# A change to a kernel

A Trainium2 kernel in Tile. Each change is traced through the code before it is run; then its result is given, and at the end why.

## The inputs

From the reference program:

~~~python
D_MODEL = 1024
BATCH = 1
SEQ = 1024
DEPTH = 2
N_EVEN = (DEPTH + 1) // 2
N_ODD = DEPTH // 2
DN_ALPHA = (2.0 * DEPTH) ** 0.25
DN_BETA = (8.0 * DEPTH) ** -0.25
RNN_WIDTH = D_MODEL // 2
RNN_HEADS = 8
RNN_HEAD_DIM = RNN_WIDTH // RNN_HEADS
CONV_WIDTH = 4
RG_C = 8.0
MLA_HEADS = 8
MLA_NOPE = 64
MLA_ROPE = 32
MLA_V = 64
MLA_Q_RANK = D_MODEL // 4
MLA_KV_RANK = D_MODEL // 8
MLA_WIDTH = MLA_HEADS * MLA_V
ROPE_THETA = 10000.0
Q_BLOCK = 128
AB_WIDTH = RNN_WIDTH + MLA_WIDTH
AB_IN = RNN_WIDTH + AB_WIDTH + MLA_Q_RANK + MLA_KV_RANK + MLA_ROPE
SSD_INNER = 2 * D_MODEL
SSD_HEAD_DIM = 64
SSD_HEADS = SSD_INNER // SSD_HEAD_DIM
SSD_GROUPS = 4
SSD_STATE = 128
SSD_CHUNK = 128
SSD_CONV_DIM = SSD_INNER + 2 * SSD_GROUPS * SSD_STATE
SSD_IN = SSD_INNER + SSD_CONV_DIM + SSD_HEADS
DEPTH_2 = 1
HEAD_DIM = 64
W_CONV = D_MODEL // 2
W_ATTN = D_MODEL - W_CONV
N_CONV_GROUPS = W_CONV // HEAD_DIM
N_ATTN_HEADS = W_ATTN // HEAD_DIM
CONV_K = 3
D_FF = 4 * D_MODEL
def setup_inputs(seed=0):
    out = dict(first_inputs(seed))
    for name, value in second_inputs(seed + 1).items():
        if name != "x":
            out[name + "_2"] = value
    return out
def setup_inputs(seed=0):
    import zlib
    import numpy as np
    out = dict(_drawn_inputs(seed))
    spreads = {}
    factors = {'ab_gate_a_b': 8.0,
     'ab_gate_x_b': 8.0,
     'mla_q_norm': 8.0,
     'mla_kv_norm': 8.0,
     'ssd_conv_b': 3.063,
     'g_ple_2': 39.678,
     'ab_conv_b': 2.729}
    for name, (base, spread) in spreads.items():
        noise = np.random.default_rng([zlib.crc32(name.encode()), seed]).standard_normal(out[name].shape)
        drawn = base * np.exp(spread * noise) if base else spread * noise
        out[name] = __import__('jax').numpy.asarray(drawn.astype(out[name].dtype))
    for name, factor in factors.items():
        out[name] = (out[name] * factor).astype(out[name].dtype)
    return out
~~~

## The kernel

This version passes the check below. Parts that the changes do not touch are left out, as marked.

~~~python
import math
from contextlib import ExitStack, contextmanager
import concourse.bass as bass
import concourse.tile as tile
from concourse import mybir
from concourse._compat import with_exitstack
F32 = mybir.dt.float32
F32R = mybir.dt.float32r
I32 = mybir.dt.int32
AF = mybir.ActivationFunctionType
A = mybir.AluOpType
AX = mybir.AxisListType
PSUM = bass.MemoryType.PSUM
T = 1024
D = 1024
HN = 512
NEG = -1.0e30
MARKS = []
OPT = dict(c1=0, DA=3, DC=3, NA=29, PA=8, HA=34,  NB=23, HB=7, SA='g', SC='g', FB=4, NP=11, NH=34, TA=3, TC=3)
ALPHA = 2.0 ** 0.5
MLA_SCALE = 96.0 ** -0.5
SB_SCALE = 64.0 ** -0.5
INV_FREQ = [
# ... lines 24 to 28 left out
VEC = {}
_VN = [("conv_w", 16), ("conv_b", 4), ("ga_b", 4), ("gx_b", 4), ("lam", 4), ("qn", 2), ("kvn", 1),
# ... lines 31 to 37 left out
NVEC = _o
class K:
    def __init__(self, ctx, tc, d, taps, stop):
# ... lines 41 to 44 left out
        self.cp = ctx.enter_context(tc.tile_pool(name="cp", bufs=1))
        self.wp = ctx.enter_context(tc.tile_pool(name="wp", bufs=3))
        self.dp = ctx.enter_context(tc.tile_pool(name="dp", bufs=1, space=bass.MemoryType.DRAM))
        cp = self.cp
        self.vec = cp.tile([128, NVEC], F32, name="vec")
        self.XH = [cp.tile([128, T], F32R, name=f"XH{k}") for k in range(8)]
        self.XL = [cp.tile([128, T], F32R, name=f"XL{k}") for k in range(8)]
        self.uid = 0
    @contextmanager
    def phase(self, ns, nh, nt=2, npv=0, tmp_p=False):
        self.ns, self.nh, self.nt, self.npv, self.tmp_p = ns, nh, nt, npv, tmp_p
        with ExitStack() as c:
            pool = lambda nm, **kw: c.enter_context(self.tc.tile_pool(name=self.nm(nm), bufs=1, reuse_waits="tile", **kw))
            self.ph = pool("ph")
            self.ap = pool("ap")
            self.pp = pool("pp", space=PSUM)
            yield
    def v(self, name, i=0, n=1):
        o, _ = VEC[name]
        return self.vec[:, o + i:o + i + n]
    def mark(self, s):
        MARKS.append((s, self.uid))
    def nm(self, s):
        self.uid += 1
        return f"{s}_{self.uid}"
    def tap(self, name, ap):
        if name in self.taps:
            self.nc.sync.dma_start(self.taps[name], ap)
    def P(self, nm, w=T):
        return self.ap.tile([128, w], F32, tag="P", bufs=self.ns, name=self.nm(nm))
    def R(self, nm):
        return self.ap.tile([128, T], F32R, tag="P", bufs=self.ns, name=self.nm(nm))
    def g(self):
        return self.pp.tile([128, T], F32, tag="g", bufs=2, name=self.nm("g"))
    def t1(self):
        return self.pp.tile([128, HN], F32, tag="t", bufs=self.nt, name=self.nm("t"))
    def u1(self):
        return self.pp.tile([128, HN], F32, tag="u", bufs=4 - self.nt - self.npv, name=self.nm("u"))
    @staticmethod
    def hs(t):
        return [t[:, 0:HN], t[:, HN:T]]
    def prs(self, hi, lo):
        return self.hs(hi), self.hs(lo)
    def pair(self, nm, sb):
        w0 = (2 * sb + 1) * 128
        if sb < 2:
            t = self.P(nm)
            return t[:, 0:w0], t[:, w0:2 * w0 + 128]
        return self.P(nm)[:, 0:w0], self.P(nm)[:, 0:w0 + 128]
    def spsum(self, how, W):
        if W <= HN and how != "g":
            return self.t1() if how == "t" else self.u1()
        return self.g()
    def X(self):
        return [self.prs(hi, lo) for hi, lo in zip(self.XH, self.XL)]
    def weights(self, ap, kt):
        nc = self.nc
        out = []
        for c in range(0, kt, 4):
            n = min(4, kt - c) * 128
            raw = self.wp.tile([128, HN], F32, tag="wr", bufs=3, name=self.nm("wr"))
            hi = self.wp.tile([128, HN], F32R, tag="wh", bufs=3, name=self.nm("wh"))
            lo = self.wp.tile([128, HN], F32R, tag="wl", bufs=3, name=self.nm("wl"))
            nc.sync.dma_start(raw[:, :n], ap[:, c * 128:c * 128 + n])
            nc.scalar.copy(hi[:, :n], raw[:, :n])
            nc.gpsimd.tensor_tensor(lo[:, :n], raw[:, :n], hi[:, :n].bitcast(F32), op=A.subtract)
            for j in range(n // 128):
                out.append((hi[:, j * 128:j * 128 + 128], lo[:, j * 128:j * 128 + 128]))
        return out
    def mm3(self, ps, w, a, start, stop):
        nc = self.nc
        nc.tensor.matmul(ps, w[0], a[0], start=start, stop=False)
        nc.tensor.matmul(ps, w[0], a[1], start=False, stop=False)
        nc.tensor.matmul(ps, w[1], a[0], start=False, stop=stop)
    def gemm(self, ps, w, act, n):
        kt = len(w)
        for k in range(kt):
            self.mm3(ps, w[k], (act[k][0][n], act[k][1][n]), k == 0, k == kt - 1)
    def gemm_full(self, ap, act, kt=None):
        w = self.weights(ap, kt or len(act))
        ps = self.g()
        self.gemm2(ps, w, act)
        return ps
    def halves(self, ws, act):
        out = [self.P("hv") for w in ws]
        for n in range(2):
            for o, w in zip(out, ws):
                ps = self.t1()
                self.gemm(ps, self.weights(w, len(act)), act, n)
                self.nc.scalar.copy(o[:, n * HN:n * HN + HN], ps)
        return out
    def gemm2(self, ps, w, act):
        kt = len(w)
        for k in range(kt):
            for n in range(2):
                s = slice(n * HN, n * HN + HN)
                self.mm3(ps[:, s], w[k], (act[k][0][n], act[k][1][n]), k == 0, k == kt - 1)
    def lo(self, eng, out, src, hi):
        eng.tensor_tensor(out, src, hi.bitcast(F32), op=A.subtract)
    def consts(self):
        nc, cp, d = self.nc, self.cp, self.d
        self.ident = cp.tile([128, 128], F32, name="ident")
        nc.sync.dma_start(self.ident, d["ident"])
        self.ident_r = cp.tile([128, 128], F32R, name="ident_r")
        nc.vector.tensor_copy(self.ident_r, self.ident)
        self.ones = cp.tile([128, 128], F32, name="ones")
        nc.vector.memset(self.ones, 1.0)
    def rstd_from(self, out, ps, scale, eps, times=1.0):
        nc, n = self.nc, out.shape[0]
        nc.scalar.preload_act_table_set("natural_log_exp_and_others")
        nc.scalar.activation(out, ps, AF.Ln, scale=scale, bias=self.eps_ap(eps)[:n])
        nc.scalar.activation(out, out, AF.Exp, scale=-0.5, bias=self.eps_ap(math.log(times))[:n] if times != 1.0 else 0.0)
    def eps_ap(self, eps):
        if not hasattr(self, "_eps"):
            self._eps = {}
        if eps not in self._eps:
            t = self.cp.tile([128, 1], F32, name=self.nm("eps"))
            self.nc.vector.memset(t, eps)
            self._eps[eps] = t
        return self._eps[eps]
    def rope_tables(self):
        nc = self.nc
        R = slice(64, 128)
        pi = self.ap.tile([128, T], I32, tag="P", bufs=self.ns, name="pos_i")
        nc.sync.dma_start(pi[R, :], self.d["pos"].partition_broadcast(64))
        fc = self.ph.tile([128, 2], F32, name="fc")
        nc.sync.dma_start(fc, self.d["fcol"])
        ang = self.P("ang")
        nc.vector.tensor_copy(ang[R], pi[R])
        nc.vector.tensor_scalar(ang[R], ang[R], fc[R, 0:1], None, op0=A.mult)
        kk = self.P("kk")
        nc.vector.tensor_scalar(kk[R], ang[R], 0.15915494309189535, 12582912.0, op0=A.mult, op1=A.add)
        nc.vector.tensor_scalar(kk[R], kk[R], -12582912.0, None, op0=A.add)
        c1 = 6.28125
        r1 = 2 * math.pi - c1
        c2 = math.floor(r1 * 2 ** 17) / 2 ** 17
        c3 = r1 - c2
        for c in (c1, c2, c3):
            nc.vector.scalar_tensor_tensor(ang[R], kk[R], -c, ang[R], op0=A.mult, op1=A.add)
        nc.vector.tensor_scalar(ang[R], ang[R], math.pi - 1e-6, -math.pi + 1e-6, op0=A.min, op1=A.max)
        cs = self.cs = self.P("cs")
        nc.vector.scalar_tensor_tensor(ang[64:96], ang[64:96], -1.0, ang[64:96], op0=A.mult, op1=A.max)
        hp = self.ph.tile([128, 1], F32, name="hp")
        nc.vector.memset(hp, math.pi / 2)
        nc.scalar.activation(cs[64:96], ang[64:96], AF.Sin, scale=-1.0, bias=hp[64:96])
        nc.scalar.activation(cs[96:128], ang[96:128], AF.Sin, scale=fc[96:128, 1:2])
    def start(self, wi):
        nc, P, R = self.nc, self.P, self.R
        ps = [self.hs(self.g()), self.hs(self.g()), [self.t1(), self.t1()], [self.u1(), self.u1()]]
        w = [(P("wr"), R("wh"), R("wl")) for m in range(4)]
        def wload(m, c):
            s = slice(c * HN, c * HN + HN)
            raw, hi, lo = (x[:, s] for x in w[m])
            nc.sync.dma_start(raw, wi[m][:, s])
            nc.scalar.copy(hi, raw)
            self.lo(nc.gpsimd, lo, raw, hi)
        def xload(k):
            raw = P("xr")
            nc.sync.dma_start(raw, self.d["xT"][k * 128:k * 128 + 128, :])
            nc.scalar.copy(self.XH[k], raw)
            self.lo(nc.vector, self.XL[k], raw, self.XH[k])
        wload(0, 0)
        xload(0)
        for m in range(1, 4):
            wload(m, 0)
        for k in range(1, 4):
            xload(k)
        for m in range(4):
            wload(m, 1)
        for k in range(4, 8):
            xload(k)
        X = self.X()
        for k in range(8):
            c = slice(k * 128, k * 128 + 128)
            for m in range(4):
                for n in range(2):
                    self.mm3(ps[m][n], (w[m][1][:, c], w[m][2][:, c]), (X[k][0][n], X[k][1][n]), k == 0, k == 7)
        return ps
    def phase_a(self):
        nc, v, P, R, d = self.nc, self.v, self.P, self.R, self.d
        wi = d["wa_in"]
        ps = self.start(wi)
        X = self.X()
# ... lines 228 to 232 left out
        RQ, RKV = P("RQ"), P("RKV")
        def evac(src, outs, gname):
            acc = None
            for i, p in enumerate(src):
                hi, lo = outs[i]
                sq = P("sq")
                for n in range(2):
# ... lines 240 to 242 left out
                    nc.scalar.activation(sq[:, s], p[n], AF.Square)
                if acc is not None:
                    nc.vector.tensor_tensor(sq, sq, acc, op=A.add)
                acc = sq
            return acc
        def norm(acc, rst, inv_n, times=1.0):
            for n in range(2):
                s = slice(n * HN, n * HN + HN)
                ps = self.t1()
                nc.tensor.matmul(ps, self.ones, acc[:, s], start=True, stop=True)
                self.rstd_from(rst[:, s], ps, inv_n, 1e-6, times)
# ... lines 254 to 263 left out
        self.krd = [self.dp.tile([32, T], F32, name=f"kr{y}d") for y in "hl"]
# ... lines 265 to 278 left out
        self.qd = [self.dp.tile([1024, T], F32, name=f"q{y}d") for y in "hl"]
        self.kd = [self.dp.tile([512, T], F32, name=f"k{y}d") for y in "hl"]
        def spill(ps, f, dst, k):
            x, hi, lo = P("x"), R("hi"), R("lo")
            nc.vector.tensor_tensor(x, ps, f, op=A.mult)
            nc.scalar.copy(hi, x)
            self.lo(nc.vector if k % 2 else nc.gpsimd, lo, x, hi)
            for a, b in zip(dst, (hi, lo)):
                nc.sync.dma_start(a[k * 128:k * 128 + 128, :], b.bitcast(F32))
# ... lines 288 to 298 left out
        self.ya = self.dp.tile([512, T], F32, name="ya")
        self.gd = self.dp.tile([512, T], F32, name="gd")
        for i in [4, 5, 6, 7, 0, 1, 2, 3]:
# ... lines 302 to 307 left out
            if i < 4:
                y = ys[i]
                nc.vector.scalar_tensor_tensor(y, y, 0.5, tg, op0=A.mult, op1=A.mult)
                nc.sync.dma_start(self.ya[i * 128:i * 128 + 128, :], y)
            else:
                nc.sync.dma_start(self.gd[i * 128 - 512:i * 128 - 384, :], tg)
        self.transposed_v(vf, self.XH)
    def rglru(self, X):
        nc, v, P, R, cp = self.nc, self.v, self.P, self.R, self.cp
        wi = self.d["wa_in"]
        hb = self.ph.tile([128, 8], F32, name="half_b")
        nc.vector.tensor_scalar(hb[:, 0:4], v("ga_b", 0, 4), 0.5, None, op0=A.mult)
        nc.vector.tensor_scalar(hb[:, 4:8], v("gx_b", 0, 4), 0.5, None, op0=A.mult)
        sp = self.ph.tile([128, 16], F32, name="sp")
# ... lines 322 to 325 left out
        nc.vector.tensor_tensor(sp[:, 0:4], sp[:, 0:4], sp[:, 8:12], op=A.add)
        nc.vector.tensor_scalar(sp[:, 4:8], sp[:, 0:4], 2.0, None, op0=A.mult)
        nc.vector.tensor_scalar(sp[:, 8:12], sp[:, 0:4], -4.0, None, op0=A.mult)
        wg = P("wg")
        wgh, wgl = R("wgh"), R("wgl")
        nc.sync.dma_start(wg, self.d["w_gate"])
        nc.scalar.copy(wgh, wg)
        self.lo(nc.gpsimd, wgl, wg, wgh)
        ys, st = [], {}
        def conv(i):
# ... lines 336 to 372 left out
    def transposed_v(self, vf, dst):
        nc = self.nc
        for kt in range(8):
            ps = self.t1()
            for p in range(4):
                nc.tensor.transpose(ps[:, p * 128:p * 128 + 128], vf[p][:, kt * 128:kt * 128 + 128], self.ident)
            o = dst[kt].rearrange("p (h c d) -> p h c d", h=8, c=2)
            s = ps.rearrange("p (h d) -> p h d", h=8)
            nc.scalar.copy(o[:, :, 0, :], s)
            self.lo(nc.vector, o[:, :, 1, :], s, o[:, :, 0, :])
    def av(self, h, sb, Pn, V, PT, out):
        nc = self.nc
        if sb % 2 == 0:
            self.pv = self.u1() if not self.npv else self.pp.tile([128, HN], F32, tag="pv", bufs=self.npv, name=self.nm("pv"))
        pv = self.pv[:, sb % 2 * 256:sb % 2 * 256 + 256]
        nk = 2 * sb + 2
        for k0 in range(0, nk, 2):
# ... lines 390 to 394 left out
            for j in range(2):
                for qi in range(2):
# ... lines 397 to 399 left out
                    nc.tensor.transpose(ps[:, c:c + 128], Pn[qi][:, (k0 + j) * 128:(k0 + j) * 128 + 128], self.ident)
            for x in [slice(0, 256), slice(384, 512)] if last else [slice(0, 512)]:
                y = slice(o + x.start, o + x.stop)
                nc.scalar.copy(th[:, y], ps[:, x])
                self.lo(nc.vector, tl[:, y], ps[:, x], th[:, y])
            for j in range(2):
                kt = k0 + j
                w = V[kt][:, h * 128:h * 128 + 128]
                c0 = 128 if kt == nk - 1 else 0
                s = slice(o + j * 256 + c0, o + j * 256 + 256)
                nc.tensor.matmul(pv[:, c0:256], w, th[:, s], start=kt == 0, stop=False)
                nc.tensor.matmul(pv[:, c0:256], w, tl[:, s], start=False, stop=kt == nk - 1)
        if sb % 2:
            tmp = self.ph.tile([64, HN], F32, tag="av", bufs=2, name=self.nm("avt"))
            nc.scalar.copy(tmp, self.pv[64:128])
            nc.vector.tensor_tensor(out, self.pv[0:64], tmp, op=A.add)
    def attend_a(self):
        nc, P, d = self.nc, self.P, self.d
        V = self.XH
        PT = [(self.XL[0], self.XL[1]), (self.XL[2], self.XL[3])]
        self.pt_i = 0
        m = P("m_raw")
        nc.sync.dma_start(m[:, :128], d["mask_le"])
        mask_le = self.ph.tile([128, 128], F32R, name="mask_le")
        nc.vector.tensor_copy(mask_le, m[:, :128])
        QH, QL = self.XL[4:6], self.XL[6:8]
        KH, KL = [[self.ph.tile([128, T], F32R, name=f"K{y}{i}") for i in range(2)] for y in "HL"]
# ... lines 427 to 432 left out
        def load(half, h):
            b = h % 2
            q, k = slice(half * HN, half * HN + HN), slice(0, half * HN + HN)
            for x in range(2):
                nc.sync.dma_start((QH, QL)[x][b][:, q].bitcast(F32), self.qd[x][h * 128:h * 128 + 128, q])
                nc.sync.dma_start((KH, KL)[x][b][0:64, k].bitcast(F32), self.kd[x][h * 64:h * 64 + 64, k])
        def scores(h, sb):
# ... lines 440 to 442 left out
            for i, p_ in zip((2 * sb, 2 * sb + 1), out):
                W = 128 * (i + 1)
                ps = self.spsum(OPT['SA'], W)
                q = (qh[:, i * 128:i * 128 + 128], ql[:, i * 128:i * 128 + 128])
                for c in range(0, W, HN):
                    e = min(W, c + HN)
                    last = e == W
                    self.mm3(ps[:, c:e], q, (kh[:, c:e], kl[:, c:e]), True, not last)
                    if last:
                        nc.tensor.matmul(ps[:, W - 128:W], self.ident_r, mask_le, start=False, stop=True)
                s_ = self.ph.tile([128, 2], F32, tag="st", bufs=8, name=self.nm("st"))
                m, r = s_[:, 0:1], s_[:, 1:2]
                nc.vector.reduce_max(m, ps[:, :W], axis=AX.X, negate=True)
                nc.scalar.activation(p_, ps[:, :W], AF.Exp, bias=m, accum_out=r)
                nc.vector.reciprocal(r, r)
                nc.gpsimd.tensor_tensor(p_, p_, r.to_broadcast([128, W]), op=A.mult)
            st[h, sb] = out
        def finish(h, sb):
            pr, j = divmod(h, 2)
            half = sb // 2
            if (half, pr) not in y:
                y[half, pr] = self.h("y")
            self.av(h, sb, st.pop((h, sb)), V, PT, y[half, pr][64 * j:64 * j + 64])
        act = [None] * 8
        def rnn_act(n):
            for i in range(4):
                x = self.h("ya")
                nc.sync.dma_start(x, self.ya[i * 128:i * 128 + 128, n * HN:n * HN + HN])
                hi, lo = self.split_h(x)
                act[i] = ([hi] * 2, [lo] * 2)
        def attn_act(n):
            for i in range(4):
                x, g = y[n, i], self.h("gt")
                nc.sync.dma_start(g, self.gd[i * 128:i * 128 + 128, n * HN:n * HN + HN])
                nc.vector.scalar_tensor_tensor(x, x, 0.5, g, op0=A.mult, op1=A.mult)
                hi, lo = self.split_h(x)
                act[4 + i] = ([hi] * 2, [lo] * 2)
        accs = []
        def out_m(n, m):
            t[m][n] = self.h("t")
            if m == 0:
                accs.append(self.h("acc"))
            self.out_part(n, m, d["wa_out"], act, d["xT"], t, ALPHA, accs[n], ps=self.u1() if n == 0 else self.t1())
        self.attend(load, scores, finish, rnn_act, attn_act, out_m, OPT['DA'])
        self.x1d = self.dp.tile([D, T], F32, name="x1d")
        for n in range(2):
# ... lines 489 to 495 left out
    def out_part(self, n, m, wd, act, res, t, alpha, acc=None, ps=None):
        nc = self.nc
        w = self.weights(wd[m], len(act))
        ps = ps or self.t1()
        self.gemm(ps, w, act, n)
        nc.sync.dma_start(t[m][n], res[m * 128:m * 128 + 128, n * HN:n * HN + HN])
        nc.vector.scalar_tensor_tensor(t[m][n], t[m][n], alpha, ps, op0=A.mult, op1=A.add)
        if acc is not None:
            if m == 1:
                nc.vector.tensor_tensor(acc, t[0][n], t[1][n], op=A.add)
            elif m:
                nc.vector.tensor_tensor(acc, acc, t[m][n], op=A.add)
    def h(self, nm, dt=F32):
        return self.ap.tile([128, HN], dt, tag="H", bufs=self.nh, name=self.nm(nm))
    def tmp(self, nm):
        return self.P(nm)[:, :HN] if self.tmp_p else self.h(nm)
    def layernorm(self, n, t, acc, gname, bname):
        nc, v = self.nc, self.v
        ps = self.u1()
        nc.tensor.matmul(ps, self.ones, acc, start=True, stop=True)
        a2 = self.tmp("a2")
        for m in range(8):
            nc.vector.scalar_tensor_tensor(t[m][n], ps, -1.0 / D, t[m][n], op0=A.mult, op1=A.add)
            if m == 0:
                nc.scalar.activation(a2, t[m][n], AF.Square)
            else:
                sq = self.tmp("sq")
                nc.scalar.activation(sq, t[m][n], AF.Square)
                nc.vector.tensor_tensor(a2, a2, sq, op=A.add)
        ps = self.u1()
        nc.tensor.matmul(ps, self.ones, a2, start=True, stop=True)
        self.rstd_from(a2, ps, 1.0 / D, 1e-5)
        for m in range(8):
            nc.vector.tensor_tensor(t[m][n], t[m][n], a2, op=A.mult)
            nc.scalar.activation(t[m][n], t[m][n], AF.Identity, scale=v(gname, m), bias=v(bname, m))
    def split_x(self, n, t):
        nc = self.nc
        s = slice(n * HN, n * HN + HN)
        for m in range(8):
            nc.scalar.copy(self.XH[m][:, s], t[m][n])
            self.lo(nc.vector, self.XL[m][:, s], t[m][n], self.XH[m][:, s])
    def phase_b(self):
        nc, v, P, R, cp, d = self.nc, self.v, self.P, self.R, self.cp, self.d
        X = self.X()
        wi = d["wb_in"]
        mask01 = self.ph.tile([128, 128], F32, name="mask01")
# ... lines 542 to 544 left out
        hw = self.ph.tile([128, 120], F32, name="hw")
# ... lines 546 to 548 left out
        ps = first.pop(0)
        H = slice(0, 32)
# ... lines 551 to 556 left out
        an = self.ph.tile([128, 1], F32, name="a_neg")
# ... lines 558 to 568 left out
        tm = self.ph.tile([128, 3, 256], F32, name="tm")
# ... lines 570 to 575 left out
        csd = self.dp.tile([8, 32, 128], F32, name="csd")
        ecd = self.dp.tile([8, 32, 128], F32, name="ecd")
        decd = self.dp.tile([32, 8], F32, name="decd")
# ... lines 579 to 581 left out
        ecl = self.ph.tile([32, 8], F32, name="ecl")
        nc.vector.tensor_copy(ecl, ecv[H, :, 127])
        nc.sync.dma_start(decd, ecl)
        dec = self.ph.tile([128, 32, 8], F32, name="dec")
        nc.sync.dma_start(dec, decd.partition_broadcast(128))
        self.yd = self.dp.tile([2 * D, T], F32, name="yd")
# ... lines 588 to 602 left out
        self.zd = self.dp.tile([2 * D, T], F32, name="zd")
        self.bcd = self.dp.tile([8 * 128, T], F32, name="bcd")
        def proj_bc(g, i):
            x = conv_silu(1 + 10 * g + i, 16 + 4 * i + g)
            k = 2 * g + i
            nc.sync.dma_start(self.bcd[k * 128:k * 128 + 128, :], x)
        def load_bc(g):
            for i in range(2):
                k = 2 * g + i
                x = P("bc")
                nc.sync.dma_start(x, self.bcd[k * 128:k * 128 + 128, :])
                bc.setdefault(g, []).append(x)
# ... lines 615 to 637 left out
        def proj_x(u, i):
            g, hg = divmod(u, 2)
            xs.setdefault(u, []).append(conv_silu(1 + 10 * g + 2 + 4 * hg + i, 4 * g + 2 * hg + i))
        def proj_z(u, i):
            g, hg = divmod(u, 2)
            ps = self.gemm_full(wi[1 + 10 * g + 4 + 4 * hg + i], X)
            o = P("z")
            nc.scalar.activation(o, ps, AF.Tanh, scale=0.5)
            nc.vector.scalar_tensor_tensor(o, o, 1.0, ps, op0=A.add, op1=A.mult)
            k = 2 * u + i
            nc.sync.dma_start(self.zd[k * 128:k * 128 + 128, :], o)
        hst, stg = {}, {}
        def stage1(u, cpair):
# ... lines 651 to 671 left out
            L = P("L")
# ... lines 673 to 688 left out
            for c in range(2):
# ... lines 690 to 695 left out
                hn = self.ph.tile([128, 256], F32, tag="hs", bufs=2, name=self.nm("hs"))
                q = pst[:, c * 256:c * 256 + 256]
                if c0 + c:
                    dv = dec[:, h0:h0 + 4, c0 + c][:, :, None].to_broadcast([128, 4, 64])
                    nc.vector.tensor_tensor(hn.rearrange("p (h d) -> p h d", h=4), hst[u][0].rearrange("p (h d) -> p h d", h=4), dv, op=A.mult)
                    nc.vector.tensor_tensor(hn, hn, q, op=A.add)
                else:
                    nc.vector.tensor_copy(hn, q)
                hh = self.ph.tile([128, 256], F32R, tag="hh", bufs=4, name=self.nm("hh"))
                hl = self.ph.tile([128, 256], F32R, tag="hl", bufs=4, name=self.nm("hl"))
# ... lines 706 to 709 left out
        def stage2(u, cpair):
# ... lines 711 to 718 left out
            for c in range(2):
                if prev[c]:
                    hh, hl = prev[c]
                    s = slice((c0 + c) * 128, (c0 + c) * 128 + 128)
                    for p in range(2):
                        q = slice(p * 128, p * 128 + 128)
                        self.mm3(poff[:, c * 256 + p * 128:c * 256 + p * 128 + 128], (hh[:, q], hl[:, q]), (ch[:, s], cl[:, s]), True, True)
            et = self.h("et")
            ev = et.rearrange("p (c q l) -> p c q l", c=2, q=2)
            for j in range(2):
                for p in range(2):
                    nc.sync.dma_start(ev[64 * j:64 * j + 64, :, p, :], ecd[c0:c0 + 2, h0 + 2 * p + j, :].partition_broadcast(64))
            zt = self.h("zt")
            zv = zt.rearrange("p (q x) -> p q x", q=2)
            nc.sync.dma_start(zv, self.zd[u * 256:u * 256 + 256, cols].rearrange("(q p) x -> p q x", q=2))
            if c0:
                nc.vector.tensor_tensor(et, et, poff, op=A.mult)
            else:
                nc.vector.memset(et[:, 0:256], 0.0)
                nc.vector.tensor_tensor(et[:, 256:], et[:, 256:], poff[:, 256:], op=A.mult)
            for p in range(2):
                nc.vector.scalar_tensor_tensor(ev[:, :, p, :], xt[p][:, cols].rearrange("p (c l) -> p c l", c=2), v("d_skip", 4 * g + 2 * hg + p),
                                               ev[:, :, p, :], op0=A.mult, op1=A.add)
            for c in range(2):
                pd = self.u1()
                for p in range(2):
                    q = slice(c * 256 + p * 128, c * 256 + p * 128 + 128)
                    s = slice(c * HN + p * 256, c * HN + p * 256 + 256)
                    self.mm3(pd[:, p * 256:p * 256 + 256], (Xh[:, q], Xl[:, q]), (Lh[:, s], Ll[:, s]), True, True)
                pv = pd.rearrange("p (q j l) -> p q j l", q=2, j=2)
                for j in range(2):
# ... lines 750 to 754 left out
            nc.sync.dma_start(self.yd[u * 256:u * 256 + 256, cols].rearrange("(q p) x -> p q x", q=2), zv)
            if g not in acc2:
                acc2[g] = P("acc2")
            sq = et
# ... lines 759 to 771 left out
        self.rsd = self.dp.tile([4, T], F32, name="rsd")
# ... lines 773 to 790 left out
        self.x1p = self.dp.tile([D, T], F32, name="x1p")
        act = []
        def part(m):
            t = P("t")
            nc.sync.dma_start(t, self.x1d[m * 128:m * 128 + 128, :])
            ps = self.g()
            self.gemm2(ps, self.weights(d["wb_out"][m][:, 0:1024], 8), act)
            nc.vector.scalar_tensor_tensor(t, t, ALPHA, ps, op0=A.mult, op1=A.add)
            nc.sync.dma_start(self.x1p[m * 128:m * 128 + 128, :], t)
# ... lines 800 to 820 left out
    def y_act(self, k, hi, lo):
        nc, v = self.nc, self.v
        if k % 4 == 0:
            self.rs = self.P("rs")
            nc.sync.dma_start(self.rs, self.rsd[k // 4:k // 4 + 1, :].partition_broadcast(128))
        y = self.P("yl")
        nc.sync.dma_start(y, self.yd[k * 128:k * 128 + 128, :])
        nc.vector.scalar_tensor_tensor(y, y, v("snorm", k), self.rs, op0=A.mult, op1=A.mult)
        nc.scalar.copy(hi, y)
        self.lo(nc.gpsimd, lo, y, hi)
        return self.prs(hi, lo)
    def finish_b(self):
        nc, v = self.nc, self.v
        act = [self.y_act(8 + k, self.R("yh"), self.R("yl")) for k in range(4)]
        t = [self.hs(self.P("t")) for m in range(8)]
        for n in range(2):
            s = slice(n * HN, n * HN + HN)
            r = self.h("rs")
            nc.sync.dma_start(r, self.rsd[3:4, s].partition_broadcast(128))
            for k in range(12, 16):
                y = self.h("yl")
                nc.sync.dma_start(y, self.yd[k * 128:k * 128 + 128, s])
                nc.vector.scalar_tensor_tensor(y, y, v("snorm", k), r, op0=A.mult, op1=A.mult)
                hi, lo = self.XH[k - 12][:, s], self.XL[k - 12][:, s]
                nc.scalar.copy(hi, y)
                self.lo(nc.gpsimd, lo, y, hi)
                if n == 0:
                    act.append(self.prs(self.XH[k - 12], self.XL[k - 12]))
        for n in range(2):
            s = slice(n * HN, n * HN + HN)
            acc = self.h("acc")
            for m in range(8):
                self.out_part(n, m, [self.d["wb_out"][i][:, 1024:2048] for i in range(8)], act, self.x1p, t, 1.0, acc)
            self.layernorm(n, t, acc, "ln2_g", "ln2_b")
            for m in range(8):
                nc.sync.dma_start(self.x2d[m * 128:m * 128 + 128, s], t[m][n])
                if f"x2_{m}" in self.taps:
                    nc.sync.dma_start(self.taps[f"x2_{m}"][:, s], t[m][n])
            self.rms_split(n, t, "g_mix")
    def rms_split(self, n, t, gname):
        nc, v = self.nc, self.v
        s = slice(n * HN, n * HN + HN)
        r = self.rms(n, t)
        for m in range(8):
            x = self.tmp("x")
            nc.vector.tensor_tensor(x, t[m][n], r, op=A.mult)
            nc.scalar.mul(self.XH[m][:, s], x, v(gname, m))
            nc.vector.scalar_tensor_tensor(self.XL[m][:, s], x, v(gname, m), self.XH[m][:, s].bitcast(F32), op0=A.mult, op1=A.subtract)
# ... lines 869 to 878 left out
        ps = self.u1()
        nc.tensor.matmul(ps, self.ones, a2, start=True, stop=True)
# ... lines 881 to 884 left out
        ps = self.u1()
# ... lines 886 to 895 left out
    def split_h(self, y):
        hi, lo = self.h("hh", F32R), self.h("hl", F32R)
        self.nc.scalar.copy(hi, y)
        self.lo(self.nc.gpsimd, lo, y, hi)
        return hi, lo
    def selectors(self):
        self.sel = self.ph.tile([128, 32], F32, name=self.nm("sel"))
        self.nc.sync.dma_start(self.sel, self.d["sel"])
        self.selT = self.ph.tile([8, 512], F32, name=self.nm("selT"))
        self.nc.sync.dma_start(self.selT, self.d["selT"])
    def project_c(self):
        nc, v, P, R, d = self.nc, self.v, self.P, self.R, self.d
        X = self.X()
        wi = d["wc_in"]
        self.selectors()
        self.cvd = self.dp.tile([512, T], F32, name="cvd")
        cc, xc = [P("cc") for i in range(4)], [P("xc") for i in range(4)]
        for n in range(2):
            s = slice(n * HN, n * HN + HN)
            for i in range(4):
                for j in range(3):
                    w = self.weights(wi[3 * i + j], 8)
                    ps = self.t1()
                    self.gemm(ps, w, X, n)
                    if j == 0:
                        nc.scalar.copy(cc[i][:, s], ps)
                    elif j == 1:
                        nc.vector.tensor_tensor(cc[i][:, s], cc[i][:, s], ps, op=A.mult)
                        nc.scalar.mul(xc[i][:, s], cc[i][:, s], v("conv2_w", 8 + i))
                        for k in range(2):
                            lo, e = max(n * HN, 2 - k), n * HN + HN
                            nc.vector.scalar_tensor_tensor(xc[i][:, lo:e], cc[i][:, lo - 2 + k:e - 2 + k], v("conv2_w", 4 * k + i), xc[i][:, lo:e], op0=A.mult, op1=A.add)
                    else:
                        nc.vector.tensor_tensor(xc[i][:, s], xc[i][:, s], ps, op=A.mult)
        cv = xc
        vf = []
        for p in range(4):
            ps = self.gemm_full(wi[12 + p], X)
            x = P("vf")
            nc.scalar.copy(x, ps)
            vf.append(x)
            if p in (1, 3):
                n = p // 2
                s = slice(n * HN, n * HN + HN)
                self.group_norm([x[:, s] for x in cv], "g_conv")
                for i in range(4):
                    nc.sync.dma_start(self.cvd[i * 128:i * 128 + 128, s], cv[i][:, s])
        self.qkd = [[self.dp.tile([512, T], F32, name=f"{x}{y}d") for y in "hl"] for x in "qk"]
        for p in range(4):
            for x in range(2):
                ps = self.gemm_full(wi[16 + 4 * x + p], X)
                hi, lo = R("qh"), R("ql")
                nc.scalar.copy(hi, ps)
                self.lo(nc.vector, lo, ps, hi)
                for dst, src in zip(self.qkd[x], (hi, lo)):
                    nc.sync.dma_start(dst[p * 128:p * 128 + 128, :], src.bitcast(F32))
        self.transposed_v(vf, self.XH)
    def attend_c(self):
        nc, v, P, R, d = self.nc, self.v, self.P, self.R, self.d
        self.selectors()
        m = P("m_raw")
        nc.sync.dma_start(m[:, :128], d["mask_lt"])
        mask_lt = self.ph.tile([128, 128], F32R, name="mask_lt")
        nc.vector.tensor_copy(mask_lt, m[:, :128])
        zero = self.ph.tile([128, 1], F32, name="zero")
        nc.vector.memset(zero, 0.0)
        V = self.XH
        PT = [(self.XL[0], self.XL[1]), (self.XL[2], self.XL[3])]
        self.pt_i = 0
        kl = self.ph.tile([128, T], F32R, name="kl")
# ... lines 966 to 968 left out
        def load(half, h):
            a, b = rows(h)
            r = slice(64 * h, 64 * h + 64)
            qst, khh = self.XL[4 + h % 2], self.XL[6 + h % 2]
            (qh, ql), (kh, klo) = self.qkd
            q, k = slice(half * HN, half * HN + HN), slice(0, half * HN + HN)
            for dst, src, c in ((qst[a], qh, q), (khh[a], kh, k), (khh[b], kh, k), (qst[b], ql, q), (kl[a], klo, k)):
                nc.sync.dma_start(dst[:, c].bitcast(F32), src[r, c])
        def scores(h, sb):
# ... lines 978 to 980 left out
            for i, sg, kp in zip((2 * sb, 2 * sb + 1), out, self.pair("kp", sb)):
                W = 128 * (i + 1)
                ps = self.spsum(OPT['SC'], W)
                qc = slice(i * 128, i * 128 + 128)
                for c in range(0, W, HN):
                    e = min(W, c + HN)
                    last = e == W
                    nc.tensor.matmul(ps[:, c:e], qst[:, qc], khh[:, c:e], start=True, stop=False)
                    nc.tensor.matmul(ps[:, c:e], qst[a, qc], kl[a, c:e], start=False, stop=not last)
                    if last:
                        nc.tensor.matmul(ps[:, W - 128:W], self.ident_r, mask_lt, start=False, stop=True)
                nc.scalar.activation(sg, ps[:, :W], AF.Sigmoid, scale=SB_SCALE)
                if i % 2 == OPT.get("kp", 1):
                    nc.scalar.activation(kp, ps[:, :W], AF.Sigmoid, scale=-SB_SCALE)
                else:
                    nc.vector.tensor_scalar(kp, sg, -1.0, 1.0, op0=A.mult, op1=A.add)
                rv = kp[:, ::-1]
# ... lines 998 to 1000 left out
        def finish(h, sb):
            pr, j = divmod(h, 2)
            half = sb // 2
            if (half, pr) not in y:
                y[half, pr] = self.h("y")
            self.av(h, sb, st.pop((h, sb)), V, PT, y[half, pr][64 * j:64 * j + 64])
        act = [None] * 8
        def conv_act(n):
            for i in range(4):
                x = self.h("cv")
                nc.sync.dma_start(x, self.cvd[i * 128:i * 128 + 128, n * HN:n * HN + HN])
                hi, lo = self.split_h(x)
                act[i] = ([hi] * 2, [lo] * 2)
        def attn_act(n):
            ys = [y[n, p] for p in range(4)]
            self.group_norm(ys, "g_attn")
            for i in range(4):
                hi, lo = self.split_h(ys[i])
                act[4 + i] = ([hi] * 2, [lo] * 2)
        def out_m(n, m):
            t[m][n] = self.h("t")
            self.out_part(n, m, d["wc_out"], act, self.x2d, t, 1.0, ps=self.u1() if n == 0 else self.t1())
        self.attend(load, scores, finish, conv_act, attn_act, out_m, OPT['DC'])
        for n in range(2):
            self.rms_split(n, t, "g_mlp")
# ... lines 1026 to 1051 left out
    def phase_d(self, t):
        nc, d, P = self.nc, self.d, self.P
        X = self.X()
        nch = 8
        def up(c):
            new = lambda nm: self.hs(self.R(nm)) if c % 2 else [self.h(nm, F32R), self.h(nm, F32R)]
            hid = [(new("hh"), new("hl")) for j in range(4)]
            def evac(j, halves, ps, q):
                nc.scalar.activation(q, ps, AF.Relu)
                nc.vector.scalar_tensor_tensor(q, ps, 0.0, q, op0=A.max, op1=A.mult)
                for i, n in enumerate(halves):
                    hi, lo = hid[j][0][n], hid[j][1][n]
                    nc.scalar.copy(hi, q[:, i * HN:i * HN + HN])
                    self.lo(nc.gpsimd, lo, q[:, i * HN:i * HN + HN], hi)
            if c == 0:
                for n in range(2):
                    for j in range(4):
                        w = self.weights(d["w_up"][j], 8)
                        ps = self.t1()
                        self.gemm(ps, w, X, n)
                        evac(j, [n], ps, P("q")[:, :HN])
            else:
                for j in range(4):
                    ps = self.gemm_full(d["w_up"][4 * c + j], X)
                    evac(j, [0, 1], ps, P("q"))
            return hid
        nxt = up(0)
        for c in range(nch):
            hid = nxt
            if c < nch - 1:
                nxt = up(c + 1)
                for m in range(8):
                    ps = self.gemm_full(d["w_down"][c * 8 + m], hid)
                    for n in range(2):
                        nc.vector.tensor_tensor(t[m][n], t[m][n], ps[:, n * HN:n * HN + HN], op=A.add)
            else:
                for n in range(2):
                    for m in range(8):
                        w = self.weights(d["w_down"][c * 8 + m], 4)
                        ps = self.t1()
                        self.gemm(ps, w, hid, n)
                        nc.vector.tensor_tensor(t[m][n], t[m][n], ps, op=A.add)
                    self.rms_split(n, t, "g_ple")
    def phase_e(self, t, out):
        nc, v, P, R, d = self.nc, self.v, self.P, self.R, self.d
        X = self.X()
        p = []
        for k in range(2):
            raw, hi, lo = P("p"), R("ph"), R("pl")
            nc.sync.dma_start(raw, d["pT"][k * 128:k * 128 + 128, :])
            nc.scalar.copy(hi, raw)
            self.lo(nc.gpsimd, lo, raw, hi)
            p.append(self.prs(hi, lo))
        for n in range(2):
# ... lines 1106 to 1119 left out
                nc.scalar.mul(t[m][n], t[m][n], v("g_fin", m))
                nc.sync.dma_start(out[m * 128:m * 128 + 128, s], t[m][n])
    def run(self, out):
        with self.phase(OPT['NA'], 0):
            self.phase_a()
        self.mark("proj_a")
        with self.phase(OPT['PA'], OPT['HA'], OPT['TA'], 0, OPT.get('tp', True)):
            self.attend_a()
        self.mark("out_a")
        self.x2d = self.dp.tile([D, T], F32, name="x2d")
        with self.phase(OPT['NB'], OPT['HB']):
            self.phase_b()
            self.mark("ssd")
            self.finish_b()
            self.mark("out_b")
            self.project_c()
        self.mark("proj_c")
        with self.phase(OPT['NP'], OPT['NH'], OPT.get('TC',2), OPT.get('VC',0), OPT.get('tp', True)):
            t = self.attend_c()
            self.mark("attn_c")
            self.phase_d(t)
            self.mark("mlp")
            self.phase_e(t, out)
        self.mark("ple")
def _cols(a):
    return a.reshape(-1, 128).T
def _mt(w, kt=None):
    k, m = w.shape
    return w.reshape(k // 128, 128, m // 128, 128).transpose(2, 1, 0, 3).reshape(m // 128, 128, k)
# ... lines 1149 to 1160 left out
    def gates(g):
        out = []
        for t in range(4):
            b = np.zeros((128, 128), f)
            b[:64, :64], b[64:, 64:] = g[2 * t], g[2 * t + 1]
            out.append(b)
        return out
# ... lines 1168 to 1185 left out
    rs = np.ones((32, T), f)
# ... lines 1187 to 1227 left out
def tile_kernel(ctx, tc, d, out, taps=None):
    k = K(ctx, tc, d, taps or {}, None)
    k.run(out)
def kernel(**inputs):
    import numpy as np
    import concourse.bacc as bacc
    from concourse.bass_utils import run_bass_kernel_spmd
    arrays = _layout(inputs)
    nc = bacc.Bacc("TRN2", target_bir_lowering=False, num_devices=1)
    d = {n: nc.dram_tensor(n, x.shape, mybir.dt.from_np(x.dtype), kind="ExternalInput").ap() for n, x in arrays.items()}
    out = nc.dram_tensor("outT", (D, T), F32, kind="ExternalOutput").ap()
    with tile.TileContext(nc, schedule_with_timeline_sim=True) as tc:
        tile_kernel(tc, d, out)
    r = run_bass_kernel_spmd(nc, [arrays], core_ids=[0])
    return np.ascontiguousarray(np.asarray(r.results[0]["outT"]).T)[None]
~~~

## The check

Each version is built for the chip and then run in the instruction-level simulator with its race detector on. The run must end, and the outputs must be finite and agree with the reference within bounds. A version can fail by a data race, a semaphore race, a deadlock, NaN or inf, wrong values, a read of memory that it has not written, or a refusal by the build. The simulator fills memory that was never written with NaN and refuses most reads of bytes that still belong to an earlier tile. Tile gives a tile its slot at its first write; tiles of one tag take their slots in the order in which the code first writes them, while other ready work may be reordered; a deadlock over slots is found when the kernel is built.

## Change 1, to the kernel above

~~~diff
--- before.py
+++ after.py
@@ -16,7 +16,7 @@
 HN = 512
 NEG = -1.0e30
 MARKS = []
-OPT = dict(c1=0, DA=3, DC=3, NA=29, PA=8, HA=34,  NB=23, HB=7, SA='g', SC='g', FB=4, NP=11, NH=34, TA=3, TC=3)
+OPT = dict(c1=1, DA=3, DC=3, NA=26, XA=3, PA=8, HA=32, EA=3,  NB=23, HB=3, EB=4, SA='g', SC='g', FB=4, NP=11, NH=31, EC=3, TA=3, TC=3)
 ALPHA = 2.0 ** 0.5
 MLA_SCALE = 96.0 ** -0.5
 SB_SCALE = 64.0 ** -0.5
@@ -51,8 +51,9 @@
         self.XL = [cp.tile([128, T], F32R, name=f"XL{k}") for k in range(8)]
         self.uid = 0
     @contextmanager
-    def phase(self, ns, nh, nt=2, npv=0, tmp_p=False):
-        self.ns, self.nh, self.nt, self.npv, self.tmp_p = ns, nh, nt, npv, tmp_p
+    def phase(self, ns, nh, nd=0, ne=0, nt=2, npv=0, tmp_p=False):
+        self.ns, self.nh, self.nd, self.ne = ns, nh, nd, ne
+        self.nt, self.npv, self.tmp_p = nt, npv, tmp_p
         with ExitStack() as c:
             pool = lambda nm, **kw: c.enter_context(self.tc.tile_pool(name=self.nm(nm), bufs=1, reuse_waits="tile", **kw))
             self.ph = pool("ph")
@@ -72,6 +73,10 @@
             self.nc.sync.dma_start(self.taps[name], ap)
     def P(self, nm, w=T):
         return self.ap.tile([128, w], F32, tag="P", bufs=self.ns, name=self.nm(nm))
+    def D(self, nm):
+        return self.ap.tile([128, T], F32, tag="D", bufs=self.nd, name=self.nm(nm))
+    def E(self, nm):
+        return self.ap.tile([128, HN], F32, tag="E", bufs=self.ne, name=self.nm(nm))
     def R(self, nm):
         return self.ap.tile([128, T], F32R, tag="P", bufs=self.ns, name=self.nm(nm))
     def g(self):
@@ -165,7 +170,7 @@
     def rope_tables(self):
         nc = self.nc
         R = slice(64, 128)
-        pi = self.ap.tile([128, T], I32, tag="P", bufs=self.ns, name="pos_i")
+        pi = self.ap.tile([128, T], I32, tag="D", bufs=self.nd, name="pos_i")
         nc.sync.dma_start(pi[R, :], self.d["pos"].partition_broadcast(64))
         fc = self.ph.tile([128, 2], F32, name="fc")
         nc.sync.dma_start(fc, self.d["fcol"])
@@ -191,15 +196,16 @@
     def start(self, wi):
         nc, P, R = self.nc, self.P, self.R
         ps = [self.hs(self.g()), self.hs(self.g()), [self.t1(), self.t1()], [self.u1(), self.u1()]]
-        w = [(P("wr"), R("wh"), R("wl")) for m in range(4)]
+        w = [(R("wh"), R("wl")) for m in range(4)]
         def wload(m, c):
             s = slice(c * HN, c * HN + HN)
-            raw, hi, lo = (x[:, s] for x in w[m])
+            raw = self.wp.tile([128, HN], F32, tag="wr", bufs=3, name=self.nm("wr"))
+            hi, lo = (x[:, s] for x in w[m])
             nc.sync.dma_start(raw, wi[m][:, s])
             nc.scalar.copy(hi, raw)
             self.lo(nc.gpsimd, lo, raw, hi)
         def xload(k):
-            raw = P("xr")
+            raw = self.D("xr")
             nc.sync.dma_start(raw, self.d["xT"][k * 128:k * 128 + 128, :])
             nc.scalar.copy(self.XH[k], raw)
             self.lo(nc.vector, self.XL[k], raw, self.XH[k])
@@ -218,7 +224,7 @@
             c = slice(k * 128, k * 128 + 128)
             for m in range(4):
                 for n in range(2):
-                    self.mm3(ps[m][n], (w[m][1][:, c], w[m][2][:, c]), (X[k][0][n], X[k][1][n]), k == 0, k == 7)
+                    self.mm3(ps[m][n], (w[m][0][:, c], w[m][1][:, c]), (X[k][0][n], X[k][1][n]), k == 0, k == 7)
         return ps
     def phase_a(self):
         nc, v, P, R, d = self.nc, self.v, self.P, self.R, self.d
@@ -326,7 +332,7 @@
         nc.vector.tensor_tensor(sp[:, 0:4], sp[:, 0:4], sp[:, 8:12], op=A.add)
         nc.vector.tensor_scalar(sp[:, 4:8], sp[:, 0:4], 2.0, None, op0=A.mult)
         nc.vector.tensor_scalar(sp[:, 8:12], sp[:, 0:4], -4.0, None, op0=A.mult)
-        wg = P("wg")
+        wg = self.D("wg")
         wgh, wgl = R("wgh"), R("wgl")
         nc.sync.dma_start(wg, self.d["w_gate"])
         nc.scalar.copy(wgh, wg)
@@ -418,7 +424,7 @@
         V = self.XH
         PT = [(self.XL[0], self.XL[1]), (self.XL[2], self.XL[3])]
         self.pt_i = 0
-        m = P("m_raw")
+        m = self.E("m_raw")
         nc.sync.dma_start(m[:, :128], d["mask_le"])
         mask_le = self.ph.tile([128, 128], F32R, name="mask_le")
         nc.vector.tensor_copy(mask_le, m[:, :128])
@@ -466,13 +472,13 @@
         act = [None] * 8
         def rnn_act(n):
             for i in range(4):
-                x = self.h("ya")
+                x = self.E("ya")
                 nc.sync.dma_start(x, self.ya[i * 128:i * 128 + 128, n * HN:n * HN + HN])
                 hi, lo = self.split_h(x)
                 act[i] = ([hi] * 2, [lo] * 2)
         def attn_act(n):
             for i in range(4):
-                x, g = y[n, i], self.h("gt")
+                x, g = y[n, i], self.E("gt")
                 nc.sync.dma_start(g, self.gd[i * 128:i * 128 + 128, n * HN:n * HN + HN])
                 nc.vector.scalar_tensor_tensor(x, x, 0.5, g, op0=A.mult, op1=A.mult)
                 hi, lo = self.split_h(x)
@@ -498,8 +504,9 @@
         w = self.weights(wd[m], len(act))
         ps = ps or self.t1()
         self.gemm(ps, w, act, n)
-        nc.sync.dma_start(t[m][n], res[m * 128:m * 128 + 128, n * HN:n * HN + HN])
-        nc.vector.scalar_tensor_tensor(t[m][n], t[m][n], alpha, ps, op0=A.mult, op1=A.add)
+        r = self.E("res")
+        nc.sync.dma_start(r, res[m * 128:m * 128 + 128, n * HN:n * HN + HN])
+        nc.vector.scalar_tensor_tensor(t[m][n], r, alpha, ps, op0=A.mult, op1=A.add)
         if acc is not None:
             if m == 1:
                 nc.vector.tensor_tensor(acc, t[0][n], t[1][n], op=A.add)
@@ -723,12 +730,12 @@
                     for p in range(2):
                         q = slice(p * 128, p * 128 + 128)
                         self.mm3(poff[:, c * 256 + p * 128:c * 256 + p * 128 + 128], (hh[:, q], hl[:, q]), (ch[:, s], cl[:, s]), True, True)
-            et = self.h("et")
+            et = self.E("et")
             ev = et.rearrange("p (c q l) -> p c q l", c=2, q=2)
             for j in range(2):
                 for p in range(2):
                     nc.sync.dma_start(ev[64 * j:64 * j + 64, :, p, :], ecd[c0:c0 + 2, h0 + 2 * p + j, :].partition_broadcast(64))
-            zt = self.h("zt")
+            zt = self.E("zt")
             zv = zt.rearrange("p (q x) -> p q x", q=2)
             nc.sync.dma_start(zv, self.zd[u * 256:u * 256 + 256, cols].rearrange("(q p) x -> p q x", q=2))
             if c0:
@@ -835,10 +842,10 @@
         t = [self.hs(self.P("t")) for m in range(8)]
         for n in range(2):
             s = slice(n * HN, n * HN + HN)
-            r = self.h("rs")
+            r = self.E("rs")
             nc.sync.dma_start(r, self.rsd[3:4, s].partition_broadcast(128))
             for k in range(12, 16):
-                y = self.h("yl")
+                y = self.E("yl")
                 nc.sync.dma_start(y, self.yd[k * 128:k * 128 + 128, s])
                 nc.vector.scalar_tensor_tensor(y, y, v("snorm", k), r, op0=A.mult, op1=A.mult)
                 hi, lo = self.XH[k - 12][:, s], self.XL[k - 12][:, s]
@@ -953,7 +960,7 @@
     def attend_c(self):
         nc, v, P, R, d = self.nc, self.v, self.P, self.R, self.d
         self.selectors()
-        m = P("m_raw")
+        m = self.E("m_raw")
         nc.sync.dma_start(m[:, :128], d["mask_lt"])
         mask_lt = self.ph.tile([128, 128], F32R, name="mask_lt")
         nc.vector.tensor_copy(mask_lt, m[:, :128])
@@ -1007,7 +1014,7 @@
         act = [None] * 8
         def conv_act(n):
             for i in range(4):
-                x = self.h("cv")
+                x = self.E("cv")
                 nc.sync.dma_start(x, self.cvd[i * 128:i * 128 + 128, n * HN:n * HN + HN])
                 hi, lo = self.split_h(x)
                 act[i] = ([hi] * 2, [lo] * 2)
@@ -1097,7 +1104,7 @@
         X = self.X()
         p = []
         for k in range(2):
-            raw, hi, lo = P("p"), R("ph"), R("pl")
+            raw, hi, lo = self.D("p") if self.nd else P("p"), R("ph"), R("pl")
             nc.sync.dma_start(raw, d["pT"][k * 128:k * 128 + 128, :])
             nc.scalar.copy(hi, raw)
             self.lo(nc.gpsimd, lo, raw, hi)
@@ -1120,21 +1127,21 @@
                 nc.scalar.mul(t[m][n], t[m][n], v("g_fin", m))
                 nc.sync.dma_start(out[m * 128:m * 128 + 128, s], t[m][n])
     def run(self, out):
-        with self.phase(OPT['NA'], 0):
+        with self.phase(OPT['NA'], 0, OPT['XA']):
             self.phase_a()
         self.mark("proj_a")
-        with self.phase(OPT['PA'], OPT['HA'], OPT['TA'], 0, OPT.get('tp', True)):
+        with self.phase(OPT['PA'], OPT['HA'], 0, OPT['EA'], OPT['TA'], 0, True):
             self.attend_a()
         self.mark("out_a")
         self.x2d = self.dp.tile([D, T], F32, name="x2d")
-        with self.phase(OPT['NB'], OPT['HB']):
+        with self.phase(OPT['NB'], OPT['HB'], 0, OPT['EB']):
             self.phase_b()
             self.mark("ssd")
             self.finish_b()
             self.mark("out_b")
             self.project_c()
         self.mark("proj_c")
-        with self.phase(OPT['NP'], OPT['NH'], OPT.get('TC',2), OPT.get('VC',0), OPT.get('tp', True)):
+        with self.phase(OPT['NP'], OPT['NH'], 0, OPT['EC'], OPT.get('TC',2), 0, True):
             t = self.attend_c()
             self.mark("attn_c")
             self.phase_d(t)
~~~

### Trace

1. The hunks, in order.
- OPT: NA 29→26, new XA=3; HA 34→32, new EA=3; HB 7→3, new EB=4; NH 34→31, new EC=3; `c1` is read in no printed line.
- `phase` gains `nd`, `ne` before `nt`.
- New helpers `D` ([128,T] F32, tag "D") and `E` ([128,HN] F32, tag "E").
- `rope_tables`: `pi` moves from tag "P" to "D".
- `start`: `wr` moves to the `wp` ring "wr", `xr` to "D", `w` becomes pairs, and the indices in the matmul shift.
- `rglru`: `wg` to "D".
- `attend_a`: `m_raw`, `ya`, `gt` to "E".
- `out_part`: the residual lands in an "E" tile; `t[m][n]` is first written by the vector operation.
- `stage2`: `et`, `zt` to "E". `finish_b`: `rs`, `yl` to "E".
- `attend_c`: `m_raw`, `cv` to "E". `phase_e`: `p` to "D" if `nd`, else "P".
- `run`: the calls pass the new counts.

2. Do the positional arguments still land? `self.phase(OPT['PA'], OPT['HA'], 0, OPT['EA'], OPT['TA'], 0, True)` gives ns=8, nh=32, nd=0, ne=3, nt=3, npv=0, tmp_p=True. The last phase gives 11, 31, 0, 3, 3, 0, True. Phase B gives 23, 3, 0, 4 and nt=2. Phase A gives 26, 0, 3, 0. Each D use (`rope_tables`, `start`, `rglru`) is reached from phase A on the printed names, and `phase_e` tests `self.nd`, which is 0, so it takes P. No tag with zero slots is asked for in printed code.

3. Space. Phase A: 26·4+3·4 = 116 KiB, as 29·4 before. Attend A: 32+64+6 = 102 against 32+68 = 100. Phase B: 92+6+8 = 106 against 92+14 = 106. Last phase: 44+62+6 = 112 against 44+68 = 112. Only attend A grows, by 2 KiB, and it is the smallest of the four in these tags. The full total cannot be formed from the printed lines.

4. `start`. First trip: `raw` is [128,512] in ring "wr" (3 slots), filled by DMA, read by `nc.scalar.copy(hi, raw)` and the gpsimd subtract, all SBUF. The subtract passes `hi`, a slice, to `lo`, which bitcasts it. Middle trip, m=3, c=0: slot 0 is reused once m=0's copy and subtract have read it. The eight `xr` tiles rotate through three D slots in code order, each freed by two readers that need nothing later. The pair indices `w[m][0]`, `w[m][1]` match the shortened tuple, which closes it.

5. `out_part`. `r` is written by DMA, then `scalar_tensor_tensor(t[m][n], r, alpha, ps, ...)` reads one SBUF and one PSUM tensor. The Trainium skill allows a VectorE instruction at most one tensor input from PSUM, and here there is one. All of `t[m][n]` is written before `acc` reads it.

6. Tag H in attend A with 32 slots. Do the tiles fit at n=1? `act` holds 16 tiles (hi and lo for 8 entries), `t[.][0]` 8, acc 2, `t[.][1]` up to 8: 34 in all. But `t[m][1]` now takes its slot only after its gemm. At the gemm for m=7, n=1 the tiles that might be held are 16+8+1+7+1 = 33. The write of `t[6][1]` can stall as the 33rd while gemm 7 runs into another of three "t" banks; that gemm is the last reader of `act`, and 16 slots come free. So 32 suffices on the printed lines, provided `attend` (left out) keeps that order.

7. Tag H in phase B with 3 slots. In `finish_b`, `acc` is one; `layernorm` takes `a2` and then `sq` in turn, with `acc` read by its matmul before. `r` and `yl` use E: `r` plus a turning `y` in 4 slots. That turns over. Uses of `self.h` in `group_norm` and of `self.tmp` in `rms` are left out.

8. Tag H in the last phase with 31 slots, in `attend_c`. At gemm m=7, n=1: `t[.][0]` 8, `act` 16, `t[0..6][1]` 7 = 31. `t[7][1]` comes after that gemm, when `act` is released. It fits.

9. The same tag in `phase_d`, which no hunk changes. `t` arrives holding 16 H tiles: `t[m][n] = self.h("t")` for 8 m and 2 n. `rms_split` reads them, and `phase_d` accumulates into them with `nc.vector.tensor_tensor(t[m][n], t[m][n], ps, ...)` to its end. The lines after the printed `rms_split` loop are left out, but `t` is only handed on in what is printed. So 16 stay live.

10. How many H tiles does `up(0)` need? `new = lambda nm: ... if c % 2 else [self.h(nm, F32R), self.h(nm, F32R)]`; with c=0 each call gives two. `hid = [(new("hh"), new("hl")) for j in range(4)]` gives 4·2·2 = 16. Each is written in `evac`: `nc.scalar.copy(hi, ...)` and `self.lo(nc.gpsimd, lo, ...)`. With `t` that is 32 against 31 slots; the earlier 34 covered it.

11. Can one hid tile come free before the last is written? First writes run n=0, j=0..3, then n=1, j=0..3. The first 15 take slots 17 to 31; the last one, the lo of j=3, n=1, asks for a 32nd. Apart from the `self.lo` in `evac`, which reads hi, readers of hid are only `gemm_full(d["w_down"][c * 8 + m], hid)` for m=0..7, each reading all four entries and both halves. `hid[0]` is released only after m=7's gemm. In `gemm2` the last steps of m=0 (k=3, n=1) read `lo` of j=3, n=1. Those steps wait for the missing tile, which waits for a release after m=7; PSUM "g" has two tiles, so m=2 cannot even begin until m=0 is evacuated. Could a `t` tile go instead? Each is read and rewritten by every later c, so none does. `act` and `y` tiles are already released and do not count. `tmp` takes P because tmp_p is True, so H has no other tenants. The cycle closes.

12. `up(1)` uses `self.R`, tag P, and gives H nothing back. For c=2, 4, 6 the same 32 would be needed, but c=0 never gets past.

13. Weighing: steps 2 to 5 close. Steps 6 and 7 lean on left-out order, and would fail in the same class if at all. Steps 10 and 11 hold on every schedule: 16 tiles of `t` and 16 of `hid` must live together in 31 slots. The forecast is a slot deadlock in tag H at `up(0)`, found when the kernel is built, before any value is computed.

Verdict before the run: it deadlocks (chance of passing: 5 in 100).

### Result

The version deadlocked.

~~~text
DeadlockException: Deadlock detected!
Tile hl_3005_16971 (needed by I-17307, InstTensorTensor from kernel.py::148) is waiting for a slot of tag 'H' of pool 'ap_2467' (bufs=31); all of that tag's slots are held by hh_2990_16956, hh_2991_16957, hh_2994_16960, hh_2995_16961, hh_2998_16964, hh_2999_16965, hh_3002_16968, hh_3003_16969, hl_2992_16958, hl_2993_16959, hl_2996_16962, hl_2997_16963, hl_3000_16966, hl_3001_16967, hl_3004_16970, t_2650_15243, t_2680_15420, t_2711_15598, t_2741_15775, t_2772_15953, t_2802_16125, t_2827_16274, t_2845_16398, t_2884_16508, t_2893_16549, t_2902_16590, t_2911_16631, t_2920_16672, t_2929_16713, t_29 [cut]
Tile wh_3123_17688 (needed by I-17691, InstTensorCopy from kernel.py::114) is waiting for a slot of tag 'wh' of pool 'wp' (bufs=3); all of that tag's slots are held by wh_3111_17589, wh_3115_17622, wh_3119_17655.
Tile wr_3134_17786 (needed by I-17789, InstDMACopy from kernel.py::113) is waiting for a slot of tag 'wr' of pool 'wp' (bufs=3); all of that tag's slots are held by wr_3122_17687, wr_3126_17720, wr_3130_17753.
Tile g_3121_17660 (needed by I-17661, InstMatmult from kernel.py::121) is waiting for a slot of tag 'g' of pool 'pp_2468' (bufs=2); all of that tag's slots are held by g_3113_17594, g_3117_17627.
If the tiles on a line above must be live at the same time, raise bufs= for their tag or give some of them another tag.
  line 1246, in kernel: with tile.TileContext(nc, schedule_with_timeline_sim=True) as tc:
~~~

## Trying a fix

Steps 10 and 11 found this fault. The message's first line has hl_3005_16971 waiting for tag H, bufs=31; it names 15 hh/hl holders, then t tiles until cut. The w_down gemms wait on that sixteenth hid tile. NH must be 32; lowering EC to 2 pays its 2 KiB.

~~~diff
--- before.py
+++ after.py
@@ -17,5 +17,5 @@
 NEG = -1.0e30
 MARKS = []
-OPT = dict(c1=1, DA=3, DC=3, NA=26, XA=3, PA=8, HA=32, EA=3,  NB=23, HB=3, EB=4, SA='g', SC='g', FB=4, NP=11, NH=31, EC=3, TA=3, TC=3)
+OPT = dict(c1=1, DA=3, DC=3, NA=26, XA=3, PA=8, HA=32, EA=3,  NB=23, HB=3, EB=4, SA='g', SC='g', FB=4, NP=11, NH=32, EC=2, TA=3, TC=3)
 ALPHA = 2.0 ** 0.5
 MLA_SCALE = 96.0 ** -0.5
~~~

Sixteen t and sixteen hid tiles fill 32 H slots exactly, so the w_down gemms can run and release hid before up(2) needs it. The last phase stays at 44+64+4 = 112 KiB. E serves m_raw, cv and res, each released after its own readers, so two slots turn over. The remaining risk is phase_e, whose left-out lines may want more H tiles beside t than 16. Chance of passing: 88 in 100.

The patched version passed the check.

The run confirms the patch as a whole: with `NH=32` and `EC=2` the check passes, so the doubt over `phase_e` is settled for these counts, though the patched version was not run on a chip. It does not show that `EC=3` would have run out of space. The patch cures the fault and keeps every move to tag "E"; it gives up one "E" slot of the last phase, so at most two such tiles can overlap there.

## Why change 1 failed

The deciding rule, that a tile waits for a free slot of its tag, is in the message; the count comes from the code. Tiles that must be live at the same time need a slot each, however many short-lived tiles have left the tag. Before the change, 34 slots in the last phase held the same 32 long-lived tiles, with two to spare.

On a chip. The build stops while the instructions are being ordered, so no program exists and nothing reaches a chip.

The trace in hindsight. The forecast was right, and steps 9 to 11 decided it. Step 11's "Each is read and rewritten by every later c, so none does" is true by the code; the list of holders does not show all sixteen `t` tiles. Step 6 counts "16+8+1+7+1 = 33" for the 32 slots of attend A and rests on the left-out `attend`; the patched version keeps `HA=32` and passes, so that doubt is settled, as is step 7's over `HB=3`. Step 8 also leans on `attend`; the patched version gives that phase 32 slots, one more than the step counted on, and the message of the failing build reports no tile of `attend_c` as waiting, and lists its `t` tiles only as holders.

To carry over. When a change lowers a tag's slot count because short-lived tiles moved to another tag, add up the tiles that must live together in every function of that phase, including those the diff does not touch, such as `phase_d` here.
